# A change to a kernel

A Trainium2 kernel in raw Bass. Each change is traced through the code before it is run; then its result is given, and at the end why.

## The inputs

From the reference program:

~~~python
D_MODEL = 1024
BATCH = 1
SEQ = 1024
DEPTH = 1
CHUNK = 64
Q_BLOCK = 128
HEAD_DIM = 64
A_HEADS = 4
A_VDIM = 2 * HEAD_DIM
B_HEADS = 8
B_LEFT_CHUNKS = 8
B_BAND = (B_LEFT_CHUNKS + 1) * CHUNK
B_REL_CLIP = 128
C_HEADS = 8
T5_BUCKETS = 32
T5_MAX_DIST = 2048
N_BRANCH = 3
A_QK_W = A_HEADS * 2 * HEAD_DIM
A_V_W = A_HEADS * A_VDIM
B_W = B_HEADS * HEAD_DIM
C_W = C_HEADS * HEAD_DIM
IN_WIDTH = 2 * A_QK_W + A_V_W + 3 * B_W + 3 * C_W + C_HEADS + N_BRANCH * D_MODEL
D_FF = -(-8 * D_MODEL // (3 * 256)) * 256
RMS_EPS = 1e-6
NEG_INF = -1e30
kernel_name = "hybrid_gated_diff_band_forget_block"
_drawn_inputs = setup_inputs
def setup_inputs(seed: int = 0) -> dict:
    key = jax.random.key(seed)
    ks = jax.random.split(key, 20)
    f32 = jnp.float32
    nrm = lambda k, shape, s: jax.random.normal(k, shape, f32) * s
    return {
        "x": nrm(ks[0], (BATCH, SEQ, D_MODEL), 1.0),
        "norm_mix_g": 1.0 + nrm(ks[1], (DEPTH, D_MODEL), 0.05),
        "w_in": nrm(ks[2], (DEPTH, D_MODEL, IN_WIDTH), D_MODEL ** -0.5),
        "b_forget": jax.random.uniform(ks[3], (DEPTH, C_HEADS), f32, 2.0, 6.0),
        "diff_lambda": nrm(ks[4], (DEPTH, 4, HEAD_DIM), 0.1),
        "diff_subln_g": 1.0 + nrm(ks[5], (DEPTH, A_VDIM), 0.05),
        "t5_table": nrm(ks[6], (T5_BUCKETS, A_HEADS), 0.5),
        "b_rel_table": nrm(ks[7], (DEPTH, B_REL_CLIP + CHUNK, B_HEADS), 0.5),
        "w_br_a": nrm(ks[8], (DEPTH, A_V_W, D_MODEL), A_V_W ** -0.5),
        "w_br_b": nrm(ks[9], (DEPTH, B_W, D_MODEL), B_W ** -0.5),
        "w_br_c": nrm(ks[10], (DEPTH, C_W, D_MODEL), C_W ** -0.5),
        "w_out": nrm(ks[11], (DEPTH, D_MODEL, D_MODEL), D_MODEL ** -0.5),
        "norm_ffn_g": 1.0 + nrm(ks[12], (DEPTH, D_MODEL), 0.05),
        "w_gate_up": nrm(ks[13], (DEPTH, D_MODEL, 2 * D_FF), D_MODEL ** -0.5),
        "w_down": nrm(ks[14], (DEPTH, D_FF, D_MODEL), D_FF ** -0.5),
        "final_norm_g": 1.0 + nrm(ks[15], (D_MODEL,), 0.05),
    }
def setup_inputs(seed=0):
    import zlib
    import numpy as np
    out = dict(_drawn_inputs(seed))
    spreads = {}
    factors = {'diff_lambda': 50.801}
    for name, (base, spread) in spreads.items():
        noise = np.random.default_rng([zlib.crc32(name.encode()), seed]).standard_normal(out[name].shape)
        drawn = base * np.exp(spread * noise) if base else spread * noise
        out[name] = __import__('jax').numpy.asarray(drawn.astype(out[name].dtype))
    for name, factor in factors.items():
        out[name] = (out[name] * factor).astype(out[name].dtype)
    return out
~~~

## The kernel

This version passes the check below. Parts that the changes do not touch are left out, as marked.

~~~python
import math
from contextlib import ExitStack
import numpy as np
import concourse.bass as bass
from concourse import mybir
F32 = mybir.dt.float32
F32R = mybir.dt.float32r
ALU = mybir.AluOpType
ACT = mybir.ActivationFunctionType
AX = mybir.AxisListType
P = 128
D = 1024
T = 1024
KT = D // P
TT = T // P
# ... lines 16 to 18 left out
A_HEADS, B_HEADS, C_HEADS = 4, 8, 8
BR_W = 512
BR_COLS = 3 * BR_W
BR_K = BR_W // P
N_BRANCH = 3
FORGET_COL = N_BRANCH * BR_COLS
GATE_COL = FORGET_COL + C_HEADS
B_LEFT = 8
REL_CLIP = 128
REL_ROWS = REL_CLIP + CHUNK
# ... lines 29 to 41 left out
B_VEC = B_SPAN + P - 1
# ... lines 43 to 45 left out
LOW_ROW = 32
# ... lines 47 to 100 left out
def build(nc, x, norm_mix_g, w_in, b_forget, diff_lambda, diff_subln_g, t5_table, b_rel_table,
          w_br_a, w_br_b, w_br_c, w_out, norm_ffn_g, w_gate_up, w_down, final_norm_g,
          t5_onehot, rel_onehot, out):
    scratch = dict(
# ... lines 105 to 108 left out
        neg_c=nc.dram_tensor("neg_c_scratch", (C_HEADS, T), F32, kind="Internal").ap(),
# ... lines 110 to 119 left out
    w_in_k = w_in[0].rearrange("(k p) n -> p k n", p=P)
    with ExitStack() as whole:
        sb = lambda name, shape, dt=F32: whole.enter_context(nc.sbuf_tensor(name, shape, dt))
        keep = dict(
            ident_r=sb("ident_r", [P, P], F32R),
            c_col=sb("c_col", [P, TT * C_HEADS]), neg_lam=sb("neg_lam", [P, 1]),
# ... lines 126 to 137 left out
        keep["small_loaded"] = whole.enter_context(nc.semaphore("small_loaded"))
# ... lines 139 to 143 left out
        block_norm(nc, ps, keep, scratch, x_tiles, norm_mix_g, w_in_k, b_forget, diff_lambda,
                   diff_subln_g, t5_table, b_rel_table, norm_ffn_g, t5_onehot, rel_onehot)
        block_attention(nc, ps, keep, scratch, w_in_k, w_br_b)
        with ExitStack() as late:
# ... lines 148 to 150 left out
            block_merge(nc, ps, keep, scratch, merged, x_tiles, w_in_k, (w_br_a, w_br_b, w_br_c), w_out)
# ... lines 152 to 158 left out
def block_norm(nc, ps, keep, scratch, x_tiles, norm_mix_g, w_in_k, b_forget, diff_lambda, diff_subln_g,
               t5_table, b_rel_table, norm_ffn_g, t5_onehot, rel_onehot):
    h_hi, h_lo = keep["h_hi"], keep["h_lo"]
    with ExitStack() as ctx:
        sb = lambda name, shape, dt=F32: ctx.enter_context(nc.sbuf_tensor(name, shape, dt))
        sem = lambda name: ctx.enter_context(nc.semaphore(name))
# ... lines 165 to 169 left out
        wf, wf_both = sb("wf", [P, KT, 8]), sb("wf_both", [P, KT, LOW_ROW + 8], F32R)
        bf = sb("bf", [C_HEADS, 1])
        lam_in, lam_prod, lam_dot = sb("lam_in", [P, 4 * HD]), sb("lam_prod", [P, 2, HD]), sb("lam_dot", [P, 2])
        lam_exp = sb("lam_exp", [P, 2])
        t5, t5_hot, t5_vec = sb("t5", [T5_BUCKETS, A_HEADS]), sb("t5_hot", [T5_BUCKETS, A_VEC]), sb("t5_vec", [A_HEADS, A_VEC])
        t5_hi, t5_lo = sb("t5_hi", [T5_BUCKETS, A_HEADS], F32R), sb("t5_lo", [T5_BUCKETS, A_HEADS], F32R)
        t5_hot_r = sb("t5_hot_r", [T5_BUCKETS, A_VEC], F32R)
        rel, rel_hi, rel_lo = sb("rel", [P, 2, B_HEADS]), sb("rel_hi", [P, 2, B_HEADS], F32R), sb("rel_lo", [P, 2, B_HEADS], F32R)
        rel_hot, rel_vec = sb("rel_hot", [P, 2, B_VEC]), sb("rel_vec", [B_HEADS, B_VEC])
        rel_hot_r = sb("rel_hot_r", [P, 2, B_VEC], F32R)
        z, na, ex, lg, lf, ones, cum, ncum = (sb(n, [C_HEADS, T]) for n in
            ("forget_z", "forget_na", "forget_ex", "forget_ln", "forget_log", "ones", "cum", "neg_cum"))
        z_low = ex
        warm = sb("warm", [C_HEADS, 1])
        x_loaded = keep["x_loaded"]
        slab_loaded, next_loaded = keep["loaded"][0:3], keep["loaded"][3]
        slab_high, slab_low = sem("slab_hi"), sem("slab_lo")
        tables_loaded, small_loaded = sem("tables_loaded"), keep["small_loaded"]
        late_loaded = sem("late_loaded")
        squared_act, squared_dve = sem("squared_act"), sem("squared_dve")
        mean_done, root_done, rstd_done = sem("mean_done"), sem("root_done"), sem("rstd_done")
        chain = sem("dve_chain")
        scaled, scaled_act = sem("x_scaled"), sem("x_scaled_act")
        turned, h_hi_done, h_lo_done = sem("x_turned"), sem("h_hi_done"), sem("h_lo_done")
        made, consts = sem("pool_made"), sem("consts_done")
        table_high, table_low = sem("table_hi"), sem("table_lo")
        vec_ready, vec_out, vec_stored, bias_stored = sem("bias_vec_ready"), sem("bias_vec_out"), sem("bias_vec_stored"), keep["bias_stored"]
        wf_split, wf_high = sem("wf_split"), sem("wf_high")
        logit, z_low_done, z_done, na_done, log_done, lf_done, cum_done = (sem(n) for n in
            ("forget_logit", "z_low_done", "z_done", "na_done", "exp_log_done", "lf_done", "cum_done"))
        neg_done, c_turned, c_out, c_stored = sem("neg_done"), sem("c_turned"), sem("c_out"), sem("c_stored")
# ... lines 201 to 206 stand in the diff
        b_cuts = [(0, 512), (512, B_VEC)]
        CUT_BANKS = (0, 1, 7, 2, 3)
        FORGET_BANK, C_BANK = 6, 4
        tables = [(t5, t5_hi, t5_lo)] + [(rel[0:n, j, :], rel_hi[0:n, j, :], rel_lo[0:n, j, :]) for j, n in ((0, P), (1, REL_ROWS - P))]
        tables[0] = tuple(x[:, :] for x in tables[0])
        def turn_bank(g):
            return bank(ps, 2 + g % 4)
        def cut_out(n):
            lo, hi = (a_cuts + b_cuts)[n]
            odd = (hi - lo) % 2
            if n < len(a_cuts):
                return t5_vec[:, lo:hi], bank(ps, CUT_BANKS[n], odd + hi - lo, A_HEADS)[:, odd:]
            return rel_vec[:, lo:hi], bank(ps, CUT_BANKS[n], odd + hi - lo, B_HEADS)[:, odd:]
# ... lines 220 to 226 stand in the diff
            sp.dma_start(rel[:, 0, :], b_rel_table[0][0:P, :]).then_inc(tables_loaded, 16)
# ... lines 228 to 234 stand in the diff
            load_slab(0, 1)
            load_slab(1, 0)
            with nc.allow_non_contiguous_dma(reason="a few hundred short runs, once"):
                sp.dma_start(keep["gain_ffn"][:, :], norm_ffn_g[0].rearrange("(k p) -> p k", p=P)).then_inc(late_loaded, 16)
                sp.dma_start(keep["gain_sub"][:, :], diff_subln_g[0].rearrange("(p a) -> p a", a=1)).then_inc(late_loaded, 16)
                sp.dma_start(bf[:, :], b_forget[0].rearrange("(p a) -> p a", a=1)).then_inc(late_loaded, 16)
            sp.dma_start(lam_in[:, :], diff_lambda[0].rearrange("(o a) d -> o (a d)", o=1).to_broadcast([P, 4 * HD])).then_inc(late_loaded, 16)
# ... lines 242 to 252 stand in the diff
            sp.dma_start(scratch["neg_c"], ncum[:, :]).then_inc(c_stored, 16)
            sp.wait_ge(c_stored, 16)
            sp.wait_ge(bias_stored, 32)
            sp.wait_ge(next_loaded, 16)
        @block.gpsimd
        def _(pool):
            nc.gpsimd.memset(ones[:, :], 1.0).then_inc(made, 1)
            nc.gpsimd.memset(ident[:, :], 0.0).then_inc(made, 1)
            pool.wait_ge(made, 2)
            nc.gpsimd.affine_select(out=ident[:, :], in_=ident[:, :], compare_op=ALU.not_equal, fill=1.0,
# ... lines 263 to 271 stand in the diff
                pool.wait_ge(slab_high, w + 1)
                for k in range(0, KT, LOW_K):
                    part = (slice(None), w % 2, slice(k, k + LOW_K))
                    nc.gpsimd.tensor_tensor(keep["w_lo"][part], keep["w_raw"][part], keep["w_hi"][part].bitcast(F32), ALU.subtract).then_inc(slab_low, 1)
                pool.wait_ge(slab_low, SLAB_PARTS * (w + 1))
        @block.scalar
        def _(act):
            def square(t):
                act.wait_ge(x_loaded[t], 16)
                if t == 3:
                    act.wait_ge(squared_act, 2)
                if t == 6:
                    act.wait_ge(squared_act, 3)
                nc.scalar.activation(junk[:, t % 4 // 2, :], x_all[:, t, :], ACT.Square,
                                     accum_out=ssq[:, t:t + 1]).then_inc(squared_act, 1)
            def take_root(n):
                lo, hi = STATS[n]
                act.wait_ge(mean_done, n + 1)
                nc.scalar.activation(root[:, lo:hi], mean[:, lo:hi], ACT.Sqrt).then_inc(root_done, 1)
            def scale(t):
                act.wait_ge(rstd_done, 1 if t < 3 else 3)
                nc.scalar.activation(x_all[:, t, :], x_all[:, t, :], ACT.Copy, scale=rstd[:, t:t + 1]).then_inc(scaled_act, 1)
            def h_high(g):
                half, k = divmod(g, KT)
                act.wait_ge(turned, g + 1)
                nc.scalar.activation(h_hi[:, k, half * HALF:(half + 1) * HALF], turn_bank(g), ACT.Copy,
                                     scale=keep["gain_mix"][:, k:k + 1]).then_inc(h_hi_done, 1)
            def slab_hi(w):
                act.wait_ge(slab_loaded[w], 16)
                if w == 2:
                    act.wait_ge(k_projected, 1)
                nc.scalar.activation(keep["w_hi"][:, w % 2, :, :], keep["w_raw"][:, w % 2, :, :], ACT.Copy).then_inc(slab_high, 1)
            def forget_low(half):
                act.wait_ge(logit, half + 1)
                nc.scalar.activation(z_low[:, half * HALF:(half + 1) * HALF], bank(ps, FORGET_BANK + half)[LOW_ROW:LOW_ROW + 8, :],
# ... lines 307 to 313 stand in the diff
            square(2)
            take_root(0)
# ... lines 316 to 333 stand in the diff
                dst, src = cut_out(n)
                act.wait_ge(vec_ready, n + 1)
                nc.scalar.activation(dst, src, ACT.Copy).then_inc(vec_out, 1)
            scale(7)
            slab_hi(0)
            for g in range(KT, KT + 4):
                h_high(g)
            forget_low(0)
            slab_hi(1)
            for g in range(KT + 4, 2 * KT):
                h_high(g)
            forget_low(1)
            act.wait_ge(lam_dots, 2)
            nc.scalar.activation(lam_exp[:, :], lam_dot[:, :], ACT.Exp).then_inc(lam_exps, 1)
            act.wait_ge(na_done, 1)
            nc.scalar.activation(ex[:, :], na[:, :], ACT.Exp).then_inc(log_done, 1)
            act.wait_ge(log_done, 1)
            nc.scalar.activation(lg[:, :], ex[:, :], ACT.Ln, bias=1.0).then_inc(log_done, 1)
            slab_hi(2)
        @block.vector
        def _(dve):
            chained = [0]
            def link(ins):
                chained[0] += 1
                ins.then_inc(chain, 1)
                dve.wait_ge(chain, chained[0])
            def square(t):
                dve.wait_ge(x_loaded[t], 16)
                nc.vector.tensor_tensor_reduce(out=junk[:, 2 + t % 4 // 2, :], in0=x_all[:, t, :], in1=x_all[:, t, :], scale=1.0, scalar=0.0,
                                               op0=ALU.mult, op1=ALU.add, accum_out=ssq[:, t:t + 1]).then_inc(squared_dve, 1)
            def stats(n):
                c = slice(*STATS[n])
                dve.wait_ge(squared_act, (2, 3, 5)[n])
                dve.wait_ge(squared_dve, (1, 1, 3)[n])
                nc.vector.tensor_scalar(mean[:, c], ssq[:, c], 1.0 / D, EPS, ALU.mult, ALU.add).then_inc(mean_done, 1)
                dve.wait_ge(mean_done, n + 1)
                dve.wait_ge(root_done, n + 1)
                newton_rstd(nc, link, rstd[:, c], mean[:, c], root[:, c], inv[:, c], tmp[:, c])
                dve.sem_inc(rstd_done, 1)
                for t in SCALED_BY_DVE[n]:
                    nc.vector.tensor_scalar(x_all[:, t, :], x_all[:, t, :], rstd[:, t:t + 1], None, ALU.mult).then_inc(scaled, 1)
            def h_low(g):
                half, k = divmod(g, KT)
                dve.wait_ge(h_hi_done, g + 1)
                part = (slice(None), k, slice(half * HALF, (half + 1) * HALF))
                nc.vector.scalar_tensor_tensor(out=h_lo[part], in0=turn_bank(g), scalar=keep["gain_mix"][:, k:k + 1],
                                               in1=h_hi[part].bitcast(F32), op0=ALU.mult, op1=ALU.subtract).then_inc(h_lo_done, 1)
            def forget_z(half):
                cols = slice(half * HALF, (half + 1) * HALF)
                dve.wait_ge(z_low_done, half + 1)
                nc.vector.scalar_tensor_tensor(out=z[:, cols], in0=bank(ps, FORGET_BANK + half, rows=C_HEADS), scalar=bf[:, :],
                                               in1=z_low[:, cols], op0=ALU.add, op1=ALU.add).then_inc(z_done, 1)
# ... lines 386 to 403 stand in the diff
                nc.vector.tensor_tensor_reduce(
                    out=lam_prod[:, j, :], in0=lam_in[:, 2 * j * HD:(2 * j + 1) * HD],
                    in1=lam_in[:, (2 * j + 1) * HD:(2 * j + 2) * HD], scale=1.0, scalar=0.0,
                    op0=ALU.mult, op1=ALU.add, accum_out=lam_dot[:, j:j + 1]).then_inc(lam_dots, 1)
            dve.wait_ge(made, 3)
            nc.vector.tensor_copy(keep["ident_r"][:, :], ident[:, :]).then_inc(consts, 1)
            for g in range(KT, KT + 4):
                h_low(g)
            forget_z(0)
            for g in range(KT + 4, 2 * KT):
                h_low(g)
            forget_z(1)
            dve.wait_ge(z_done, 2)
            nc.vector.scalar_tensor_tensor(out=na[:, :], in0=z[:, :], scalar=-1.0, in1=z[:, :], op0=ALU.mult, op1=ALU.min).then_inc(na_done, 1)
            link(nc.vector.tensor_scalar(keep["gain_sub"][:, :], keep["gain_sub"][:, :], 1.0 - LAM_INIT, None, ALU.mult))
            dve.wait_ge(lam_exps, 1)
            link(nc.vector.tensor_tensor(lam_dot[:, 0:1], lam_exp[:, 0:1], lam_exp[:, 1:2], ALU.subtract))
            link(nc.vector.tensor_scalar(keep["neg_lam"][:, :], lam_dot[:, 0:1], LAM_INIT, -1.0, ALU.add, ALU.mult))
            dve.wait_ge(log_done, 2)
            nc.vector.scalar_tensor_tensor(out=lf[:, :], in0=z[:, :], scalar=0.0, in1=lg[:, :], op0=ALU.min, op1=ALU.subtract).then_inc(lf_done, 1)
            dve.wait_ge(lf_done, 1)
            nc.vector.tensor_tensor_scan(cum[:, :], ones[:, :], lf[:, :], 0.0, ALU.mult, ALU.add).then_inc(cum_done, 1)
            dve.wait_ge(cum_done, 1)
            nc.vector.tensor_scalar(ncum[:, :], cum[:, :], -1.0, None, ALU.mult).then_inc(neg_done, 1)
            dve.wait_ge(c_turned, 1)
            nc.vector.tensor_copy(keep["c_col"][:, :], bank(ps, C_BANK, TT * C_HEADS)).then_inc(c_out, 1)
        @block.tensor
        def _(pe):
            def turn(g):
                half, k = divmod(g, KT)
                if k == 0 and half:
                    pe.wait_ge(scaled, 6)
# ... lines 436 to 438 left out
                if g == KT:
                    pe.wait_ge(vec_out, len(a_cuts) + len(b_cuts))
# ... lines 441 to 447 left out
            def cut(n):
                lo, hi = (a_cuts + b_cuts)[n]
                lo -= (hi - lo) % 2
                out = bank(ps, CUT_BANKS[n], hi - lo, A_HEADS if n < len(a_cuts) else B_HEADS)
                if n >= len(a_cuts):
                    pe.wait_ge(h_lo_done, CUT_BANKS[n] + 3)
                if n < len(a_cuts):
                    pe.wait_ge(made, 5)
                    pe.wait_ge(table_low, 1)
                    parts = [(t5_hi[:, :], t5_hot_r[:, lo:hi]), (t5_lo[:, :], t5_hot_r[:, lo:hi])]
                else:
                    pe.wait_ge(made, 7)
                    pe.wait_ge(table_low, 3)
                    parts = [(table[1 + x], rel_hot_r[0:rows, j, lo:hi])
                             for j, (table, rows) in enumerate(zip(tables[1:], (P, REL_ROWS - P))) for x in range(2)]
                for x, (table, hot) in enumerate(parts):
                    last = nc.tensor.matmul(out, table, hot, start=x == 0, stop=x == len(parts) - 1)
                last.then_inc(vec_ready, 1)
            def forget(half):
                cols = slice(half * HALF, (half + 1) * HALF)
                pe.wait_ge(wf_split, 1)
                if half:
                    pe.wait_ge(vec_out, len(a_cuts))
                pe.wait_ge(h_lo_done, half * KT + KT)
                out = bank(ps, FORGET_BANK + half)
                for k in range(KT):
                    last = nc.tensor.matmul(out[0:LOW_ROW + 8, :], wf_both[:, k, :], h_hi[:, k, cols], start=k == 0, stop=k == KT - 1)
                    for low in {0: (0, 1), KT - 1: ()}.get(k, (k + 1,)):
                        nc.tensor.matmul(out[0:8, :], wf_both[:, low, 0:8], h_lo[:, low, cols], start=False, stop=False)
                last.then_inc(logit, 1)
            def project(w, half, ks=range(KT)):
                cols = slice(half * HALF, (half + 1) * HALF)
                for k in ks:
                    if half == 0 and k % LOW_K == 0:
                        pe.wait_ge(slab_low, SLAB_PARTS * w + k // LOW_K + 1)
                    last = three_passes(nc, bank(ps, 2 * w + half), keep["w_hi"][:, w, k, :], keep["w_lo"][:, w, k, :],
                                        h_hi[:, k, cols], h_lo[:, k, cols], k == 0, k == KT - 1)
                return last
            pe.wait_ge(made, 3)
            pe.wait_ge(scaled, 2)
            for j in range(2):
                for g in range(4):
                    turn_block(g, j)
            pe.wait_ge(scaled_act, 1)
            for g in range(4):
                turn_block(g, 2)
# ... lines 494 to 504 stand in the diff
                turn(g)
            project(0, 0)
            for g in range(KT + 4, 2 * KT):
                turn(g)
            pe.wait_ge(h_lo_done, KT + 5)
            project(1, 0, range(0, KH))
            forget(1)
            project(0, 1).then_inc(k_projected, 1)
            project(1, 0, range(KH, KT))
            project(1, 1)
            pe.wait_ge(cum_done, 1)
            for i in range(TT):
                last = nc.tensor.transpose(ps[:, C_BANK * HALF + i * C_HEADS:C_BANK * HALF + (i + 1) * C_HEADS],
                                           cum[:, i * P:(i + 1) * P], ident[0:C_HEADS, 0:C_HEADS])
            last.then_inc(c_turned, 1)
def newton_rstd(nc, link, rstd, mean, root, inv, tmp):
    link(nc.vector.reciprocal(inv, root))
    link(nc.vector.tensor_tensor(tmp, inv, inv, ALU.mult))
    link(nc.vector.tensor_tensor(tmp, tmp, mean, ALU.mult))
    link(nc.vector.tensor_scalar(tmp, tmp, -0.5, 1.5, ALU.mult, ALU.add))
    link(nc.vector.tensor_tensor(rstd, inv, tmp, ALU.mult))
def block_attention(nc, ps, keep, scratch, w_in_k, w_br_b):
    h_hi, h_lo, ident = keep["h_hi"], keep["h_lo"], keep["ident_r"][:, :].bitcast(F32)
    with ExitStack() as ctx:
        sb = lambda name, shape, dt=F32: ctx.enter_context(nc.sbuf_tensor(name, shape, dt))
        sem = lambda name: ctx.enter_context(nc.semaphore(name))
        q_st = sb("q_stack", [P, 2, 2, T], F32R)
        k_st = sb("k_stack", [P, 2, 4, T], F32R)
# ... lines 533 to 542 left out
        also = lambda name, shape, dt, begins: nc.alloc_sbuf_tensor_at(name, shape, dt, offset=begins)
# ... lines 544 to 567 left out
        scaled = [sem("probs_scaled_even"), sem("probs_scaled_odd")]
# ... lines 569 to 605 left out
        def _(sp):
            def load_slab(w):
                unit, j = divmod(w, 3)
                b, u = divmod(unit, UPB)
                col = b * BR_COLS + PART[j] * BR_W + u * P if w <= LAST_SLAB else GATE_COL + D + (w - LAST_SLAB - 1) * P
                sp.wait_ge(w_split, w - 1)
                sp.dma_start(w_raw[:, w % 2, :, :], w_in_k[:, :, col:col + P]).then_inc(w_loaded[w % 2], 16)
# ... lines 613 to 646 left out
            for unit in range(UNITS):
                load_slab(3 * unit + 4)
                load_slab(3 * unit + 5)
# ... lines 650 to 660 left out
                load_slab(3 * unit + 6)
# ... lines 662 to 676 left out
        def _(pool):
# ... lines 678 to 700 left out
            def sum_part(n, first, parts):
# ... lines 702 to 704 left out
                for x, (sign, block) in enumerate(parts):
# ... lines 706 to 738 left out
        def _(act):
# ... lines 740 to 775 left out
            def scale_probs(b, c, s):
                row = probs_of(b, s)[:, 0:tiles_of(b, place_of(b, s)[0])[1] * P]
                act.wait_ge(rinv_ready, UPB * UNIT_OUTS + STEPS * (c["unit"] - UPB) + (s + 1))
                nc.scalar.activation(row, row, ACT.Copy, scale=rinv[:, s % 4:s % 4 + 1]).then_inc(scaled[0], 1)
            def chunks_hi(b, c, s):
                done, tile = chunks_through(b, s - 1), 0
                i, m = place_of(b, s)
                for j, size in enumerate(chunks_of(b, i)):
# ... lines 784 to 851 left out
        def _(dve):
# ... lines 853 to 880 left out
            def read_scores(b, c, s):
# ... lines 882 to 896 left out
                if b == 2:
                    h = 2 * c["local"] + m
                    c_q = keep["c_col"][:, i * C_HEADS + h:i * C_HEADS + h + 1]
                    dve.wait_ge(scores_read, c["step"] + (s + 1))
                    nc.vector.tensor_scalar(shift[:, col], neg_max[:, col], c_q, c_q, ALU.subtract, ALU.add).then_inc(shift_ready, 1)
            def chunks_low(b, c, s):
                done, tile = chunks_through(b, s - 1), 0
                i, m = place_of(b, s)
                for j, size in enumerate(chunks_of(b, i)):
# ... lines 906 to 916 left out
            def scale_probs(b, c, s):
# ... lines 918 to 921 left out
                if s % 2 == 1:
                    dve.wait_ge(rinv_ready, UPB * UNIT_OUTS + turns)
                    nc.vector.tensor_scalar(row, row, rinv[:, s % 4:s % 4 + 1], None, ALU.mult).then_inc(scaled[1], 1)
# ... lines 925 to 998 left out
        def _(pe):
# ... lines 1000 to 1043 left out
            def turn_probs(b, c, s):
# ... lines 1045 to 1049 left out
                else:
                    pe.wait_ge(scaled[s % 2], STEPS // 2 * (c["unit"] - UPB) + (s // 2 + 1))
                    src = probs_of(b, s)
                tile = 0
                for j, size in enumerate(chunks_of(b, i)):
# ... lines 1055 to 1061 left out
            def times_v_a(c, i):
# ... lines 1063 to 1067 left out
                for j, size in enumerate(chunks_of(0, i)):
# ... lines 1069 to 1129 left out
            unit_body(2, 1, 1)
def block_merge(nc, ps, keep, scratch, merged, x_tiles, w_in_k, w_br, w_out):
    h_hi, h_lo, ident = keep["h_hi"], keep["h_lo"], keep["ident_r"][:, :].bitcast(F32)
    with ExitStack() as ctx:
        sb = lambda name, shape, dt=F32: ctx.enter_context(nc.sbuf_tensor(name, shape, dt))
        sem = lambda name: ctx.enter_context(nc.semaphore(name))
        o_flat = keep["bias"].rearrange("p u m t -> p (u m t)")
        o_first_hi, o_first_lo = sb("o_hi", [P, BR_K, T], F32R), sb("o_lo", [P, BR_K, T], F32R)
        sig = sb("gate_sigmoid", [P, 4, HALF])
        sig_in = sb("gate_in", [P, 2, T])
        prod = sig[:, 2:4, :]
        ssq, mean, root, inv, tmp, rstd = (sb("sub_" + n, [P, TT * A_HEADS]) for n in ("ssq", "mean", "root", "inv", "tmp", "rstd"))
        also = lambda name, shape, dt, begins: nc.alloc_sbuf_tensor_at(name, shape, dt, offset=begins)
        t1_sum, t2_sum = keep["t_sums_loaded"]
        t1_hi, t2_hi = (also(f"gate_t{n}_hi", [P, KH, HALF], F32R, 112640 + 8192 * n) for n in range(2))
        t1_lo, t2_lo = (also(f"gate_t{n}_lo", [P, KH, HALF], F32R, 129024 + 8192 * n) for n in range(2))
        t3_hi, t3_lo = (also(f"gate_t2_{name}", [P, KH, HALF], F32R, 145408 + 8192 * n) for n, name in enumerate(("hi", "lo")))
        t3_sum = also("gate_t2_sum", [P, KH, HALF], F32, 145408 + 8192)
        h_lo_sum = also("gate_h_lo_sum", [P, KT, T], F32, 34816)
        h_hi_room = also("gate_h_hi_room", [P, KH, T], F32, 2048)
        extra = also("gate_w_more", [P, 8, HALF], F32R, 161792)
        res = keep["residual"] = also("residual", [P, TT, D], F32, 178176)
        a_in = h_lo_sum[:, 0:KH, :].rearrange("p k t -> p (k t)").rearrange("p (t f) -> p t f", t=TT)
        sq = h_hi_room[:, 0, :].rearrange("p (n f) -> p n f", n=2)
        o_tile = h_hi_room[:, 1, :].rearrange("p (n f) -> p n f", n=2)
        o_hi = [o_first_hi, keep["act_hi"], h_hi[:, KH:KT, :]]
        o_lo = [o_first_lo, keep["act_lo"], h_lo[:, KH:KT, :]]
        w_raw, w_hi, w_lo = keep["w_raw"], keep["w_hi"], keep["w_lo"]
        b_part = lambda whole, q: whole[:, (q + 1) % 2, 0:BR_K, :]
# ... lines 1159 to 1165 stand in the diff
        logits_done = sem("early_sigmoids_done")
        b_high, b_split = sem("branch_w_hi"), sem("branch_w_split")
        squared, ssq_done, mean_done, root_done = sem("sub_squared"), sem("sub_ssq"), sem("sub_mean"), sem("sub_root")
        chain = sem("merge_chain")
        out_loaded, out_high, out_low = sem("w_out_loaded"), sem("w_out_hi"), sem("w_out_lo")
        m_high, m_low = sem("merged_first_hi"), sem("merged_first_lo")
        staged, turned, o_hi_done, o_lo_done = sem("heads_staged"), sem("o_turned"), sem("o_hi_done"), sem("o_lo_done")
        gate_ready, branch_ready = sem("gate_ready"), sem("branch_ready")
        sig_done, gated, added = sem("sig_done"), sem("gated_done"), sem("merge_summed")
        gate_raw, up_raw, summed, high, low, product, first_out, joined, t_sums, t_high, t_low = (keep[n] for n in (
            "gate_raw", "up_raw", "w_summed", "w_high", "w_low", "product", "first_out", "joined", "t_sums", "t_high", "t_low"))
        ORDER = (1, 2, 0)
        TILES = N_BRANCH * KT
        PLAIN_BANKS = (5, 7)
        PAIRED = 2
        ALL_PRODUCTS = PRODUCTS * GATE_PAIRS
        A_1, A_2, SUM_1, SUM_2, SUM_3, B_2, SUM_4 = range(PRODUCTS)
        BANK_OF = (0, 4, 2, 1, 3, 5, 6)
        U, A_EARLY, X, V, B_LATE, B_EARLY, A_LATE = range(1, JOINS + 1)
        SIG_ORDER = {"a_early": 1, "b_late": 2, "b_early": 3, "a_late": 4}
        flat2 = lambda ap: ap.rearrange("p k n -> p (k n)")
        split_n = lambda ap: ap.rearrange("p (k n) -> p k n", n=P)
        loaded_a, loaded_b = ((flat2(w_raw[:, n, :, :]), sig_in[:, n, :]) for n in range(2))
        def raw(f, n):
            a, b = loaded_a[f % 2], loaded_b[f % 2]
            if n in (SUM_1, SUM_2, SUM_3):
                at = (SUM_1, SUM_2, SUM_3).index(n)
                return keep["bias"][:, 0, at // 2, at % 2 * HALF:(at % 2 + 1) * HALF]
            return {A_1: a[:, 0:HALF], A_2: a[:, HALF:D], SUM_4: b[:, 0:HALF], B_2: b[:, HALF:D]}[n]
# ... lines 1195 to 1215 left out
        def gate_columns(q):
            b, nt = divmod(q, KT)
            col = GATE_COL + ORDER[b] * D + nt * P
            return w_in_k[:, :, col:col + P]
# ... lines 1220 to 1225 left out
        def _(sp):
# ... lines 1227 to 1237 left out
            def load_branch(q):
                b, nt = divmod(q, KT)
                src = w_br[ORDER[b]][0].rearrange("(k p) n -> p k n", p=P)[:, :, nt * P:(nt + 1) * P]
                sp.dma_start(b_part(w_raw, q) if q else first_b_raw, src).then_inc(b_loaded[q % 2], 16)
# ... lines 1242 to 1257 left out
            for f in range(GATE_PAIRS):
                if f + 2 < GATE_PAIRS:
                    sp.wait_ge(low, PRODUCTS * (f + 1))
# ... lines 1261 to 1263 left out
                elif f + 1 == GATE_PAIRS:
                    sp.wait_ge(low, ALL_PRODUCTS)
# ... lines 1266 to 1309 left out
        def _(pool):
            pool.wait_ge(o_lo_done, 4)
            for f in range(GATE_PAIRS):
                pool.wait_ge(gate_raw, 16 * (f + 1))
                pool.wait_ge(up_raw, 16 * (f + 1))
                if f:
                    pool.wait_ge(low, PRODUCTS * f)
                nc.gpsimd.tensor_tensor(raw(f, SUM_1), raw(f, SUM_4), raw(f, B_2), ALU.add).then_inc(summed, 1)
                pool.wait_ge(summed, 4 * f + 1)
                nc.gpsimd.tensor_tensor(raw(f, SUM_2), raw(f, SUM_1), raw(f, A_1), ALU.subtract).then_inc(summed, 1)
                nc.gpsimd.tensor_tensor(raw(f, SUM_3), raw(f, A_1), raw(f, SUM_4), ALU.subtract).then_inc(summed, 1)
                pool.wait_ge(summed, 4 * f + 3)
                nc.gpsimd.tensor_tensor(raw(f, SUM_4), raw(f, A_2), raw(f, SUM_2), ALU.subtract).then_inc(summed, 1)
        @block.scalar
        def _(act):
# ... lines 1325 to 1347 left out
            def w_high(f, n):
# ... lines 1349 to 1358 left out
                nc.scalar.activation(c_hi[n], raw(f, n), ACT.Copy).then_inc(high, 1)
# ... lines 1360 to 1368 left out
            def branch_hi(q):
                act.wait_ge(b_loaded[q % 2], B_FROM[q % 2] + 16 * (q // 2 + 1))
# ... lines 1371 to 1436 left out
        def _(dve):
# ... lines 1438 to 1458 left out
            def w_low(f, n):
                dve.wait_ge(high, PRODUCTS * f + n + 1)
                nc.vector.tensor_tensor(c_lo[n], raw(f, n), c_hi[n].bitcast(F32), ALU.subtract).then_inc(low, 1)
# ... lines 1462 to 1558 left out
        def _(pe):
# ... lines 1560 to 1565 left out
            def pair(f):
                for p in range(PRODUCTS):
                    pe.wait_ge(low, PRODUCTS * f + p + 1)
# ... lines 1569 to 1632 left out
def block_ffn(nc, ps, keep, scratch, merged, x_tiles, w_out, w_gate_up, w_down, final_norm_g, out):
# ... lines 1634 to 1639 left out
    with ExitStack() as ctx:
        sb = lambda name, shape, dt=F32: ctx.enter_context(nc.sbuf_tensor(name, shape, dt))
        sem = lambda name: ctx.enter_context(nc.semaphore(name))
# ... lines 1643 to 1648 left out
        also = lambda name, shape, dt, begins: nc.alloc_sbuf_tensor_at(name, shape, dt, offset=begins)
# ... lines 1650 to 1685 left out
        squared, mean_done, root_done, scaled, turned, h2_hi, h2_lo = (sem("res_" + n) for n in
            ("squared", "mean_done", "root_done", "scaled", "turned", "h_hi", "h_lo"))
# ... lines 1688 to 1703 left out
        gate_raw, up_raw, summed, high, low, product, first_out, joined, t_sums, t_high, t_low = (keep[n] for n in (
# ... lines 1705 to 1721 left out
        FIRST_SLABS = [(kind, i, SLABS_OUT + n, (SLABS_OUT + n) % 2, (SLABS_OUT + n) // 2) for n, (kind, i) in enumerate(FIRST)]
# ... lines 1723 to 1734 left out
        raw = {GATE_A: w_raw[:, 0, 0:HALF], GATE_B: w_raw[:, 0, HALF:D], "up_a": w_raw[:, 1, 0:HALF], UP_B: w_raw[:, 1, HALF:D]}
        raw[SUM_4] = raw["up_a"]
        for n, b in ((SUM_1, 0), (SUM_2, 1), (SUM_3, 2)):
            raw[n] = keep["bias"][:, 0, b // 2, b % 2 * HALF:(b % 2 + 1) * HALF]
# ... lines 1739 to 1754 left out
        def _(sp):
# ... lines 1756 to 1760 left out
            def load_tile(h):
# ... lines 1762 to 1764 left out
                else:
                    sp.wait_ge(low, PRODUCTS * (f - 1) + GATE_B + 1)
# ... lines 1767 to 1771 left out
                else:
                    sp.wait_ge(low, PRODUCTS * f)
# ... lines 1774 to 1824 left out
            sp.wait_ge(scaled, TT)
# ... lines 1826 to 1857 left out
            for q in range(P_S3, PRODUCTS):
                for part, (lo, hi) in enumerate(PARTS):
# ... lines 1860 to 1876 left out
        def _(pool):
            for h in TILES:
# ... lines 1879 to 1883 left out
                nc.gpsimd.tensor_tensor(raw[SUM_1], raw["up_a"], raw[UP_B], ALU.add).then_inc(summed, 1)
# ... lines 1885 to 1887 left out
                nc.gpsimd.tensor_tensor(raw[SUM_2], raw[SUM_1], raw[GATE_A], ALU.subtract).then_inc(summed, 1)
                if h > 2:
                    pool.wait_ge(product, PRODUCTS * (f - 1) + (SUM_3 + 1))
                nc.gpsimd.tensor_tensor(raw[SUM_3], raw[GATE_A], raw["up_a"], ALU.subtract).then_inc(summed, 1)
# ... lines 1892 to 1894 left out
                nc.gpsimd.tensor_tensor(raw[SUM_4], raw[GATE_B], raw[SUM_2], ALU.subtract).then_inc(summed, 1)
# ... lines 1896 to 1906 left out
        def _(act):
            def split_hi(slab):
                kind, i, number, raw, loads = slab
                act.wait_ge(w_loaded[raw], 16 * loads + 16)
                slot_free(act, kind)
                nc.scalar.activation(w_hi[kind], w_raw[:, raw, :], ACT.Copy).then_inc(w_hi_done, 1)
            def silu_part(j, halves=(0, 1)):
                for x, half in enumerate(halves):
# ... lines 1915 to 1919 left out
            def square(t, col):
                if t >= 2:
                    act.wait_ge(squared, col - 1)
                nc.scalar.activation(junk[:, t % 2, :], res[:, t, :], ACT.Square, accum_out=ssq[:, col:col + 1]).then_inc(squared, 1)
# ... lines 1924 to 1933 left out
            def take_squares(tiles, norm):
                for t in tiles:
# ... lines 1936 to 1938 left out
                    square(t, norm * TT + t)
# ... lines 1940 to 1943 left out
            def h_high(half):
                for k in range(KT):
                    g = half * KT + k
                    act.wait_ge(turned, g + 1)
                    nc.scalar.activation(h_hi[:, k, half * HALF:(half + 1) * HALF], turn_bank(g), ACT.Copy,
                                         scale=keep["gain_ffn"][:, k:k + 1]).then_inc(h2_hi, 1)
                    if half and k % KH == KH - 1:
                        for x in range(KH):
                            back_k = k - KH + 1 + x
                            act.wait_ge(h2_lo, half * KT + back_k + 1)
                            nc.scalar.activation((h22_raw if k >= KH else h12_raw)[:, x, :], turn_bank(half * KT + back_k), ACT.Copy,
                                                 scale=keep["gain_ffn"][:, back_k:back_k + 1]).then_inc(h2_hi, 1)
# ... lines 1956 to 1958 left out
            h_high(0)
            take_squares(range(5, 8), 0)
            take_root(1, 0)
            h_high(1)
# ... lines 1963 to 1967 left out
            def w_high(h, n):
# ... lines 1969 to 1981 left out
                nc.scalar.activation(c_hi[n], raw[n], ACT.Copy).then_inc(high, 1)
            def step_high(n):
                q, k = divmod(n, KB)
                if n == 0:
                    act.wait_ge(product, PRODUCTS * LAST_TILE + SUM_1 + 1)
                    act.wait_ge(low, PRODUCTS * (LAST_TILE + 1))
# ... lines 1988 to 2091 left out
        def _(dve):
# ... lines 2093 to 2097 left out
            def split_lo(slab):
                kind, i, number, raw, _ = slab
                dve.wait_ge(w_hi_done, number + 1)
                nc.vector.tensor_tensor(w_lo[kind], w_raw[:, raw, :], w_hi[kind].bitcast(F32),
# ... lines 2102 to 2121 left out
            def h_low(half, ks):
                for k in ks:
                    g = half * KT + k
                    part = (slice(None), k, slice(half * HALF, (half + 1) * HALF))
                    dve.wait_ge(h2_hi, g + 1 + (KH if half and k >= KH else 0))
                    nc.vector.scalar_tensor_tensor(out=h_lo[part], in0=turn_bank(g), scalar=keep["gain_ffn"][:, k:k + 1],
                                                   in1=h_hi[part].bitcast(F32), op0=ALU.mult, op1=ALU.subtract).then_inc(h2_lo, 1)
            def scale(half, tiles):
                for t in tiles:
                    if half:
                        dve.wait_ge(turned, KT)
                    nc.vector.tensor_scalar(normed[:, t, :], res[:, 4 * half + t, :], rstd[:, 4 * half + t:4 * half + t + 1],
                                            None, ALU.mult).then_inc(scaled, 1)
# ... lines 2135 to 2166 left out
            h_low(0, range(0, 4))
            add_group(group, [14])
            h_low(0, range(4, KT))
# ... lines 2170 to 2172 left out
            h_low(1, range(KT))
# ... lines 2174 to 2187 left out
            def w_low(h, n):
# ... lines 2189 to 2193 left out
                dve.wait_ge(high, PRODUCTS * f + (n + 1))
                nc.vector.tensor_tensor(c_lo[n], raw[n], c_hi[n].bitcast(F32),
                                        ALU.subtract).then_inc(low, 1)
# ... lines 2197 to 2326 left out
            def take(q):
# ... lines 2328 to 2340 left out
                elif q == P_S2:
# ... lines 2342 to 2345 left out
                    for number, (rows, cols) in enumerate(((4, RIGHT), (4, LEFT), (0, RIGHT))):
# ... lines 2347 to 2389 left out
        def _(pe):
# ... lines 2391 to 2400 left out
            def tile(h):
                f = tile_number(h)
                for p in range(PRODUCTS):
                    pe.wait_ge(low, PRODUCTS * f + (p + 1))
# ... lines 2405 to 2441 left out
            def turn(half, ks):
                pe.wait_ge(scaled, 4 * half + 4)
# ... lines 2444 to 2540 left out
~~~

## The check

Each version is built for the chip and then run in the instruction-level simulator with its race detector on. The run must end, and the outputs must be finite and agree with the reference within bounds. A version can fail by a data race, a semaphore race, a deadlock, NaN or inf, wrong values, a read of memory that it has not written, or a refusal by the build. The simulator fills memory that was never written with NaN and refuses most reads of bytes that still belong to an earlier tile.

## Change 1, to the kernel above

~~~diff
--- before.py
+++ after.py
@@ -201,6 +201,7 @@
         lam_dots, lam_exps = sem("lam_dots"), sem("lam_exps")
         k_projected = sem("k_projected")
         SLAB_PARTS = KT // LOW_K
+        X_FIRST = 6
         STATS = ((0, 3), (3, 4), (4, 8))
         SCALED_BY_DVE = ((0, 1), (3,), (4, 5, 6))
         a_cuts = [(0, 512), (512, 1024), (1024, A_VEC)]
@@ -220,7 +221,7 @@
         block = ctx.enter_context(nc.Block())
         @block.sync
         def _(sp):
-            for t in range(4):
+            for t in range(X_FIRST):
                 sp.dma_start(x_all[:, t, :], x_tiles[:, t, :]).then_inc(x_loaded[t], 16)
             sp.dma_start(t5[:, :], t5_table).then_inc(tables_loaded, 16)
             sp.dma_start(t5_hot[:, :], t5_onehot).then_inc(tables_loaded, 16)
@@ -228,7 +229,7 @@
             sp.dma_start(rel[0:REL_ROWS - P, 1, :], b_rel_table[0][P:REL_ROWS, :]).then_inc(tables_loaded, 16)
             sp.dma_start(rel_hot[:, 0, :], rel_onehot[0:P, :]).then_inc(tables_loaded, 16)
             sp.dma_start(rel_hot[0:REL_ROWS - P, 1, :], rel_onehot[P:REL_ROWS, :]).then_inc(tables_loaded, 16)
-            for t in range(4, TT):
+            for t in range(X_FIRST, TT):
                 sp.dma_start(x_all[:, t, :], x_tiles[:, t, :]).then_inc(x_loaded[t], 16)
             def load_slab(w, part):
                 sp.dma_start(keep["w_raw"][:, w % 2, :, :], w_in_k[:, :, part * BR_W:part * BR_W + P]).then_inc(slab_loaded[w], 16)
@@ -242,11 +243,11 @@
             sp.wait_ge(vec_out, len(a_cuts) + len(b_cuts))
             sp.dma_start(scratch["vec_a"], t5_vec[:, :]).then_inc(vec_stored, 16)
             sp.dma_start(scratch["vec_b"], rel_vec[:, :]).then_inc(vec_stored, 16)
+            sp.wait_ge(slab_low, SLAB_PARTS)
+            load_slab(2, 2)
             sp.wait_ge(vec_stored, 32)
             sp.dma_start(scratch["bias_a"], bass.AP(scratch["vec_a"].tensor, 0, [[0, P], [A_VEC, A_HEADS], [1, A_VEC]])).then_inc(bias_stored, 16)
             sp.dma_start(scratch["bias_b"], bass.AP(scratch["vec_b"].tensor, 0, [[0, P], [B_VEC, B_HEADS], [1, B_VEC]])).then_inc(bias_stored, 16)
-            sp.wait_ge(slab_low, SLAB_PARTS)
-            load_slab(2, 2)
             sp.wait_ge(slab_low, 2 * SLAB_PARTS)
             sp.dma_start(keep["w_raw"][:, 1, :, :], w_in_k[:, :, BR_W + P:BR_W + 2 * P]).then_inc(next_loaded, 16)
             sp.wait_ge(neg_done, 1)
@@ -263,9 +264,11 @@
                                     base=0, pattern=[[-1, P]], channel_multiplier=1).then_inc(made, 1)
             pool.wait_ge(made, 3)
             nc.gpsimd.memset(wf_both[:, :, :].bitcast(F32), 0.0).then_inc(made, 1)
-            pool.wait_ge(tables_loaded, 96)
-            pool.wait_ge(scaled, 3)
+            pool.wait_ge(tables_loaded, 112)
             nc.gpsimd.tensor_copy(t5_hot_r[:, :], t5_hot[:, :]).then_inc(made, 1)
+            for n, (raw, high, low) in enumerate(tables):
+                pool.wait_ge(table_high, n + 1)
+                nc.gpsimd.tensor_tensor(low, raw, high.bitcast(F32), ALU.subtract).then_inc(table_low, 1)
             nc.gpsimd.tensor_copy(rel_hot_r[:, 0, :], rel_hot[:, 0, :]).then_inc(made, 1)
             nc.gpsimd.tensor_copy(rel_hot_r[0:REL_ROWS - P, 1, :], rel_hot[0:REL_ROWS - P, 1, :]).then_inc(made, 1)
             for w in range(3):
@@ -307,7 +310,7 @@
                                      ACT.Copy).then_inc(z_low_done, 1)
             with nc.allow_non_contiguous_dma(reason="a few hundred short runs, once"):
                 act.dma_start(keep["gain_mix"][:, :], norm_mix_g[0].rearrange("(k p) -> p k", p=P)).then_inc(small_loaded, 16)
-                act.dma_start(wf[:, :, :], w_in_k[:, :, FORGET_COL:FORGET_COL + C_HEADS]).then_inc(small_loaded, 16)
+                act.dma_start(wf[:, :, :], w_in_k[:, :, FORGET_COL:FORGET_COL + C_HEADS]).then_inc(tables_loaded, 16)
             act.wait_ge(made, 1)
             nc.scalar.activation(warm[:, :], ones[:, 0:1], ACT.Sqrt)
             square(0)
@@ -316,18 +319,19 @@
             square(3)
             scale(2)
             take_root(1)
-            act.wait_ge(tables_loaded, 96)
+            act.wait_ge(squared_act, 3)
+            square(4)
+            act.wait_ge(small_loaded, 16)
+            for g in range(5):
+                h_high(g)
+            act.wait_ge(tables_loaded, 112)
             for raw, high, _ in tables:
                 nc.scalar.activation(high, raw, ACT.Copy).then_inc(table_high, 1)
-            act.wait_ge(small_loaded, 32)
+            h_high(5)
             act.wait_ge(made, 4)
             nc.scalar.activation(wf_both[:, :, 0:8], wf[:, :, :], ACT.Copy).then_inc(wf_high, 1)
-            for g in range(4):
-                h_high(g)
-            act.wait_ge(squared_act, 3)
-            square(4)
-            for g in range(4, KT):
-                h_high(g)
+            h_high(6)
+            h_high(7)
             square(6)
             take_root(2)
             for n in range(len(a_cuts) + len(b_cuts)):
@@ -386,18 +390,15 @@
             square(1)
             stats(0)
             stats(1)
-            for n, (raw, high, low) in enumerate(tables):
-                dve.wait_ge(table_high, n + 1)
-                nc.vector.tensor_tensor(low, raw, high.bitcast(F32), ALU.subtract).then_inc(table_low, 1)
             dve.wait_ge(squared_dve, 1)
             square(5)
-            for g in range(4):
+            dve.wait_ge(small_loaded, 16)
+            for g in range(KT - 1):
                 h_low(g)
-            square(7)
             dve.wait_ge(wf_high, 1)
             nc.vector.tensor_tensor(wf_both[:, :, LOW_ROW:LOW_ROW + 8], wf[:, :, :], wf_both[:, :, 0:8].bitcast(F32), ALU.subtract).then_inc(wf_split, 1)
-            for g in range(4, KT):
-                h_low(g)
+            h_low(KT - 1)
+            square(7)
             stats(2)
             dve.wait_ge(late_loaded, 64)
             for j in range(2):
@@ -494,11 +495,9 @@
             pe.wait_ge(scaled, 3)
             for g in range(4):
                 turn_block(g, 3).then_inc(turned, 1)
-            for n in range(len(a_cuts)):
-                cut(n)
             for g in range(4, KT):
                 turn(g)
-            for n in range(len(a_cuts), len(a_cuts) + len(b_cuts)):
+            for n in range(len(a_cuts) + len(b_cuts)):
                 cut(n)
             forget(0)
             for g in range(KT, KT + 4):
@@ -1159,7 +1158,7 @@
         first_b_raw = keep["bias"][:, 0, 1, HALF:T].rearrange("p (k n) -> p k n", n=P)
         sum_loaded, sig_loaded = keep["loaded"][0:2], keep["loaded"][2:4]
         SUM_FROM, SIG_FROM = 32, 16
-        b_loaded, B_FROM = [keep["small_loaded"], sem("branch_w_loaded")], [32, 0]
+        b_loaded, B_FROM = [keep["small_loaded"], sem("branch_w_loaded")], [16, 0]
         stored, STORED_FROM = [keep["bias_stored"], keep["gates_stored"]], [112, 32]
         b_rest_loaded, c_loaded = sem("b_heads_loaded"), sem("c_heads_loaded")
         a_loaded = [sem("a_heads_loaded0"), sem("a_heads_loaded1")]
~~~

### Trace

**Step 1. The hunks in order.**
- `X_FIRST = 6`: x tiles 0 to 5 are loaded before the tables, tiles 6 and 7 after (`x_all`, `x_loaded[t]`).
- SP: `load_slab(2, 2)` with its `slab_low` wait moves ahead of `wait_ge(vec_stored, 32)`.
- Pool: `tables_loaded` wait goes from 96 to 112, the `scaled` wait goes, and the three table subtractions (`table_low`) arrive.
- ACT: the `wf` load now increments `tables_loaded`. `square(4)` and `h_high(0..4)` come before the table copies, and `h_high(5)` before the `wf_both` copy.
- DVE: the subtractions leave, a `small_loaded` wait of 16 arrives, `h_low(0..6)` precedes the `wf` split, and `square(7)` follows `h_low(7)`.
- PE: cuts 0 to 2 move after `turn(4..7)`.
- Merge: `B_FROM[0]` is 16 instead of 32.

**Step 2. Counts on `tables_loaded`.** SP issues `t5`, `t5_hot`, two `rel` and two `rel_hot` loads: six, or 96. The `wf` load from ACT makes seven, or 112. Two queues now feed one semaphore. Can a wait pass on the wrong mixture? The two printed waits are both 112, the whole total, so every participating DMA engine has posted. The Trainium skill's DMA page says that only the full increment shows that data landed, and the full sum of all seven is what is awaited.

**Step 3. `small_loaded`.** In this block only `gain_mix` now feeds it: 16. ACT and DVE wait for 16. Merge waits `B_FROM[0] + 16 * (q // 2 + 1)`, so 32 for q=0 and 48 for q=2. The old base of 32 matched exactly two loads, and 16 matches one. A stale base would have hung ACT; the last hunk closes that.

**Step 4. Who orders `wf` now?** ACT reads `wf` in the `wf_both` copy after `wait_ge(tables_loaded, 112)`, and `made >= 4` covers the memset. DVE reads `wf` after `wait_ge(wf_high, 1)`, which follows ACT's read. The zero fill, the high columns 0:8 and the low columns 32:40 are thus ordered in a chain. `forget` still waits `wf_split`.

**Step 5. Subtraction on Pool.** Operands: `raw` F32, `high.bitcast(F32)`, output `low` F32R, all SBUF, with matching partition ranges (32, 128, 64 rows). Pool already does the same form for `w_lo`. No PSUM operand appears. Before each one, `pool.wait_ge(table_high, n + 1)` covers ACT's write, and `raw` is covered by 112. Pool's `made` sequence is 1 `ones`, 2 and 3 `ident`, 4 `wf_both`, 5 `t5_hot_r`, then three `table_low` increments, then 6 and 7. PE waits `made` 5 and `table_low` 1 for cuts 0 to 2, and 7 and 3 for cuts 3 and 4. The increments of each semaphore still come from one engine, and the counts name the right writes. No added Pool instruction reads what an earlier Pool instruction wrote or overwrites what one read or wrote, and the Pool operands here all start at partition 0, so the skew between Q7 cores is not met.

The removed `scaled` wait protected no buffer here: `t5_hot_r` is a separate `sb` allocation whose inputs are covered by 112.

**Step 6. Slab 2 early.** It overwrites `w_raw[:, 0]`, which holds slab 0. ACT reads slab 0 in `slab_hi(0)`, Pool waits `slab_high >= 1` before its parts, and SP waits `slab_low >= SLAB_PARTS`. Both readers are finished. Does `slab_low` depend on the bias stores now behind it? It needs `slab_hi(0)`, reached after the `vec_out` copies and `scale(7)`, neither needing `bias_stored`. SP's `vec_stored` DMAs are issued before the wait. The scratch read still follows `vec_stored >= 32`.

**Step 7. Squares.** ACT order is 0, 2, 3, 4, 6, using `junk` rows 0, 1, 1, 0, 1. `square(3)` waits 2; `square(4)` follows `squared_act >= 3`; `square(6)` waits 3, covering `square(3)`. DVE order is 1, 5, 7, with rows 2, 2, 3; `square(5)` follows `squared_dve >= 1`. `stats(2)` needs 5 and 3, which are the totals. `x_loaded[4]` and `x_loaded[5]` are each fed by one DMA. The scaling of tiles 4 to 6 and 7 occurs after `stats(2)`, so in-place writes follow the square reads.

**Step 8. Could the new order deadlock?** First trip: PE's `turn_block(0..3, 3)` needs `scaled` 3, from `stats(1)`, which needs ACT's `square(3)` and `take_root(1)`, all earlier. ACT `h_high(0)` needs `turned` 1; DVE `h_low(0)` needs `h_hi_done` 1. `h_high(4)` needs `turn(4)`, which reuses bank 2. Its release wait lies in left-out lines; a wait for `h_lo_done` 1 would be met by `h_low(0)`, which needs nothing from the tables. PE has no cut before `turn(4)` now, so the table chain cannot block it.

Middle: after `h_high(4)` ACT waits 112, issued wholly by unblocked queues, copies the tables, does `h_high(5)`, then `wf_high`, then `h_high(6)`. DVE's `h_low(6)` comes before its `wf_high` wait, and ACT sets `wf_high` before `h_high(6)`: no cycle.

Last: `h_high(7)`, `square(6)`, then `take_root(2)` waits `mean_done` 3. DVE reaches it after `wf_split`, `h_low(7)` and `square(7)`. ACT's `vec_out` copies then meet PE's cuts, which need only Pool's table work and `h_lo_done` 5 and 6. The trip finishes.

**Step 9. Banks of the moved cuts.** Cuts use banks 0, 1, 7, 2, 3. Turns use 2 + g % 4. Bank 2 last held g=4, and cut 3 waits `h_lo_done` 5; bank 3 held g=5, and cut 4 waits 6. `h_low(g)` itself follows `h_high(g)`, so both readers have left. Did `turn(4)` rely on waits inside the moved cuts? Those were `made` 5 and `table_low` 1; the latter came from DVE before any `h_low`, so it could not have released bank 2. The inputs of `turn(4..7)`, x tiles 0 to 3 and `ident`, are covered by `scaled` 3, `scaled_act` 1 and `made` 3 before it. `turn(8)` waits `vec_out` 5, and `project(0, 0)` into bank 0 comes after. `forget(1)` into bank 7 still waits `vec_out` 3.

**Step 10. `gain_mix` for `h_low`.** The pointer scalar is now covered by DVE's own `wait_ge(small_loaded, 16)`, besides the path through `h_hi_done`.

**Step 11. Weighing.** No fault was found, and the arithmetic is unchanged: the same subtraction moves to another engine. The riskiest new access is PE reading `t5_lo` and `rel_lo` written by Pool, closed by `pe.wait_ge(table_low, 1)` and `pe.wait_ge(table_low, 3)`. Next is the slab 2 overwrite, closed by `sp.wait_ge(slab_low, SLAB_PARTS)`. What remains open is the left-out waits in `turn`. The forecast is that this version should pass.

Verdict before the run: it passes the check (chance of passing: 88 in 100).

### Result

The version passed the check.

## Why change 1 passed

A near version failed with a semaphore race:

~~~text
SemaphoreRace: Activation (I-148) waits for semaphore $114 small_loaded >= 16, which can be met by Activation (I-127) (incremented it to 16) and also by Activation (I-128) (incremented it to 32): on hardware the wait may pass after either.
~~~

From that version to this one:

~~~diff
--- before.py
+++ after.py
@@ -265,5 +265,5 @@
             pool.wait_ge(made, 3)
             nc.gpsimd.memset(wf_both[:, :, :].bitcast(F32), 0.0).then_inc(made, 1)
-            pool.wait_ge(tables_loaded, 96)
+            pool.wait_ge(tables_loaded, 112)
             nc.gpsimd.tensor_copy(t5_hot_r[:, :], t5_hot[:, :]).then_inc(made, 1)
             for n, (raw, high, low) in enumerate(tables):
@@ -311,5 +311,5 @@
             with nc.allow_non_contiguous_dma(reason="a few hundred short runs, once"):
                 act.dma_start(keep["gain_mix"][:, :], norm_mix_g[0].rearrange("(k p) -> p k", p=P)).then_inc(small_loaded, 16)
-                act.dma_start(wf[:, :, :], w_in_k[:, :, FORGET_COL:FORGET_COL + C_HEADS]).then_inc(small_loaded, 16)
+                act.dma_start(wf[:, :, :], w_in_k[:, :, FORGET_COL:FORGET_COL + C_HEADS]).then_inc(tables_loaded, 16)
             act.wait_ge(made, 1)
             nc.scalar.activation(warm[:, :], ones[:, 0:1], ACT.Sqrt)
@@ -325,9 +325,8 @@
             for g in range(5):
                 h_high(g)
-            act.wait_ge(tables_loaded, 96)
+            act.wait_ge(tables_loaded, 112)
             for raw, high, _ in tables:
                 nc.scalar.activation(high, raw, ACT.Copy).then_inc(table_high, 1)
             h_high(5)
-            act.wait_ge(small_loaded, 32)
             act.wait_ge(made, 4)
             nc.scalar.activation(wf_both[:, :, 0:8], wf[:, :, :], ACT.Copy).then_inc(wf_high, 1)
@@ -394,5 +393,5 @@
             dve.wait_ge(squared_dve, 1)
             square(5)
-            dve.wait_ge(small_loaded, 32)
+            dve.wait_ge(small_loaded, 16)
             for g in range(KT - 1):
                 h_low(g)
@@ -1160,5 +1159,5 @@
         sum_loaded, sig_loaded = keep["loaded"][0:2], keep["loaded"][2:4]
         SUM_FROM, SIG_FROM = 32, 16
-        b_loaded, B_FROM = [keep["small_loaded"], sem("branch_w_loaded")], [32, 0]
+        b_loaded, B_FROM = [keep["small_loaded"], sem("branch_w_loaded")], [16, 0]
         stored, STORED_FROM = [keep["bias_stored"], keep["gates_stored"]], [112, 32]
         b_rest_loaded, c_loaded = sem("b_heads_loaded"), sem("c_heads_loaded")
~~~

The easiest place to break was the early start of `h_high` on ACT: it needs `gain_mix` while the `wf` load may still be in flight. In the near version both ACT loads incremented `small_loaded`, and a wait for 16 stood before `h_high`. The message shows it: `small_loaded >= 16` could be met by I-127 (to 16) and also by I-128 (to 32), likely the `gain_mix` and `wf` loads in issue order. So 16 did not prove that `gain_mix` had landed. The DMA skill page states the same danger: with two DMAs in flight on one semaphore, the later one's engine completions can fill the earlier one's count.

This version sends the `wf` load to `tables_loaded`. `small_loaded` then has one DMA in this block, and 16 is its whole total. On `tables_loaded` seven loads make 112, and both printed waits, on ACT and Pool, ask for 112, so no partial sum is trusted. ACT's copy of `wf` follows its own 112 wait, and DVE's read follows `wf_high`. `B_FROM` falls to 16, which lowers merge's first wait from 48 to 32, with one load fewer below it.

On a chip. No chip run of this version is shown, and a pass in the simulator leaves that open.

The trace in hindsight. The forecast was right. Steps 2 and 3 decided it: 112 is the full sum of seven loads, and `small_loaded` has a single load of 16 before merge adds to it.

Step 3 holds in "A stale base would have hung ACT", though not necessarily at the first wait. A base of 32 makes merge's first wait 48, which the load for q=2 could supply only if issued ahead of that wait. But n even-numbered branch loads bring the semaphore only to 16 + 16n, while the wait for the last of them would ask for 32 + 16n. The calls themselves lie in left-out lines.

Step 9 holds: before the change `table_low` was incremented by DVE ahead of any `h_low`, so the moved cuts' wait on it did not release bank 2. The release wait of `turn(4)` itself is left out. Step 8 guessed at that wait; the pass settles it for the simulator.

To carry over. When a wait is lowered so that it no longer covers a second DMA in flight on the same semaphore, check that the second DMA's increment is ordered after the wait or after the increments that the wait counts; if it is ordered after neither, give that DMA another semaphore and recount every wait and later base on both.
